# Adaptive-norm transformer with mixed attention, expert retrieval, gated linear attention and FFNs

A Trainium2 kernel in Tile, and a series of changes to it. Each change is traced through the code, then its result is given.

The kernel runs 256 tokens of width 1024 through `first_mix`, `peer`, `hybrid`, `ffn(0)`, `gla` and `ffn(1)`, with tokens held as two blocks `tb` of 128. Weights arrive by DMA on the sync queue; most of those that TensorE multiplies are split into a high and a low part, and each product with a split weight is three TensorE matmuls into PSUM. `accumulate` adds weight blocks into four `acc` banks, two halves for each `tb`; the last `stag` blocks are kept in `held` so that `done(0, ...)` can start while `acc[1]` is still being summed. Data dependences and slot releases are tracked for every tile. `after` adds ordering edges without a semaphore between chosen instructions, mostly TensorE matmuls and transposes.

## The inputs

The reference program's inputs, by name, type and shape:

~~~text
x: float32 [1, 256, 1024]
c: float32 [1, 1024]
w_ada: float32 [1, 1024, 6144]
b_ada: float32 [1, 6144]
g_norm_mix: float32 [1, 1024]
w_in: float32 [1, 1024, 3080]
b_forget: float32 [1, 8]
g_out_fox: float32 [1, 64]
g_out_sb: float32 [1, 64]
w_out: float32 [1, 1024, 1024]
g_norm_ffn: float32 [1, 1024]
w_query: float32 [1, 1024, 2048]
sub_keys: float32 [1, 8, 2, 128, 128]
expert_down: float32 [1, 16384, 1024]
expert_up: float32 [1, 16384, 1024]
g_final: float32 [1024]
hy_w_in_2: float32 [1, 1024, 3072]
diff_lambda_2: float32 [1, 4, 64]
diff_subln_2: float32 [1, 128]
hy_w_out_2: float32 [1, 1024, 1024]
gla_w_in_2: float32 [1, 1024, 3088]
gla_w_gate_up_2: float32 [1, 16, 512]
gla_b_gate_2: float32 [1, 512]
gla_norm_2: float32 [1, 256]
gla_w_out_2: float32 [1, 1024, 1024]
ln_mix_g_2: float32 [2, 1024]
ln_mix_b_2: float32 [2, 1024]
ffn_w1_2: float32 [2, 1024, 4096]
ffn_w2_2: float32 [2, 4096, 1024]
ln_ffn_g_2: float32 [2, 1024]
ln_ffn_b_2: float32 [2, 1024]
~~~

## The kernel

This version passes the check below. Parts that the changes do not touch are left out, as marked.

~~~python
import math
from contextlib import ExitStack
import concourse.bass as bass
from concourse import act_sets
from concourse import mybir
F32 = mybir.dt.float32
F32R = mybir.dt.float32r
BF16 = mybir.dt.bfloat16
U32 = mybir.dt.uint32
U8 = mybir.dt.uint8
AF = mybir.ActivationFunctionType
ALU = mybir.AluOpType
AX = mybir.AxisListType
P = 128
T = 256
D = 1024
KD = 8
NEG = -1e30
ALPHA = 4 ** 0.25
NH_RING = 19
LATE = [None, None] + ["wx"] * 4
NBIG = 10
VD = ()
MS = [0] * 5 + [4, 0, 4] * 3 + [0] * 2
DD = 1
EXP_LN = [s.name for s in act_sets.SETS].index("natural_log_exp_and_others")
_COLS = [("c", 8), ("b_ada", 48), ("g_mix", 8), ("g_ffn", 8), ("g_fox", 1), ("g_sb", 1), ("b_f", 1),
         ("b_gate", 4), ("gla_norm", 2), ("subln", 1), ("mg", 16), ("mb", 16), ("fg", 16), ("fb", 16), ("g_fin", 8)]
_CO = {}
_o = 0
for _n, _w in _COLS:
    _CO[_n] = (_o, _w)
    _o += _w
NCOLS = _o
_CC = [("ident", 128), ("foxm", 128), ("sbm", 128), ("negu", 128), ("ones", 128), ("nones", 128),
       ("iota", 128), ("iota16", 16), ("e8", 8), ("low", 3)]
_KO = {}
_o = 0
for _n, _w in _CC:
    _KO[_n] = (_o, _w)
    _o += _w
NCONST = _o
LEVELS = [64, 32, 16, 8, 4, 2, 1, 0]
class Kern:
    def __init__(self, nc, tc, A):
        self.nc, self.tc, self.A = nc, tc, A
        self.n = 0
        self.rr = 0
        self.turned = []
        self.late = []
    def nm(self, s):
        self.n += 1
        return f"{s}_{self.n}"
    def t(self, pool, shape, dt=F32, tag=None, bufs=None):
        return pool.tile(shape, dt, name=self.nm(tag), tag=tag, **({} if bufs is None else {"bufs": bufs}))
    def pa(self):
        return self.t(self.psa, [P, 512], F32, "a")
    def pg(self):
        return self.t(self.psg, [P, 512], F32, "g")
    def pacc(self):
        return self.t(self.psc, [P, 512], F32, "acc")
    def tap(self, name, idx, ap):
        if name in self.A:
            self.nc.sync.dma_start(idx(self.A[name]), ap)
    def col(self, name, j=0, w=1):
        o, _ = _CO[name]
        return self.cols[:, o + j:o + j + w]
    def cst(self, name):
        o, w = _KO[name]
        return self.const[:, o:o + w]
    def load(self, src, tag="raw", bufs=4):
        raw = self.t(self.pw if tag == "raw" else self.pe, [P, 1024], F32, tag, bufs=bufs)
        self.loaded = self.nc.sync.dma_start(raw, src)
        return raw
    def split(self, raw, lo_eng=None, tag=None, bufs=8):
# ... lines 76 to 82 left out
        if lo_eng is None:
            self.rr += 1
            lo_eng = nc.gpsimd if self.rr % 3 == 0 else nc.vector
        lo_eng.tensor_sub(lo, raw, hi.bitcast(F32))
        return hi, lo
    def wblock(self, src, lo_eng=None, tag=None, bufs=8):
        return self.split(self.load(src), lo_eng, tag, bufs)
    def mm3(self, out, L, R, start, stop):
        mm = self.nc.tensor.matmul
        ins = mm(out, L[0], R[0], start=start, stop=False)
        mm(out, L[0], R[1], start=False, stop=False)
        mm(out, L[1], R[0], start=False, stop=stop)
        return ins
    def feat(self, out, src, X, lo_eng=None):
        hi, lo = self.wblock(src, lo_eng)
        hv = hi.rearrange("p (k n) -> p k n", k=KD)
        lv = lo.rearrange("p (k n) -> p k n", k=KD)
        ins = [self.mm3(out, (hv[:, k, :], lv[:, k, :]), (X[0][:, k, :], X[1][:, k, :]), k == 0, k == KD - 1)
               for k in range(KD)]
        self.last = ins[-1]
        return ins
    def rows(self, acc, W, XT, tb, first, last, halves=(0, 1)):
        mm = self.nc.tensor.matmul
        xh = XT[0][:, tb * P:(tb + 1) * P]
        xl = XT[1][:, tb * P:(tb + 1) * P]
        ops = [(xh, W[0]), (xh, W[1]), (xl, W[0])]
        ins = []
        for i, (x, w) in enumerate(ops):
            for hf in halves:
                ins.append(mm(acc[hf], x, w[:, hf * 512:(hf + 1) * 512], start=first and i == 0, stop=last and i == 2))
        return ins
    def accumulate(self, num, stag, W, X, done, early=0, pin=6, prev=lambda n, tb: ()):
        acc = [[self.pacc() for _ in range(2)] for _ in range(2)]
        held = []
        for n in range(num):
            x = X(n)
            l = n - (num - stag)
            w = W(n, l if l >= 0 else None)
            front = self.rows(acc[0], w, x, 0, n == 0, n == num - 1)
            self.after(front[0], prev(n, 0))
            held.append((n, w, x))
            if early - 1 <= n < num - stag:
                for n, w, x in held:
                    self.after(self.rows(acc[1], w, x, 1, n == 0, n == num - 1)[0], prev(n, 1))
                held = []
        self.turned, self.front = [], front[-1]
        if done:
            done(0, acc[0])
        for hf in range(2):
            for j, (n, w, x) in enumerate(held):
                mm = self.rows(acc[1], w, x, 1, n == 0, n == num - 1, (hf,))[0]
                self.after(mm, prev(n, 1))
                if hf and j == pin:
                    self.after(mm, self.turned)
        if done:
            done(1, acc[1])
        return acc
    def token_major(self, srcs, X, tags=(), done=None, order=None, lo_eng=None, **kw):
        order = order or list(range(len(srcs)))
        def W(n, l):
            return self.wblock(srcs[order[n]], lo_eng, None if l is None else tags[l])
        return self.accumulate(len(srcs), len(tags), W, lambda n: (X[0][:, order[n], :], X[1][:, order[n], :]), done, **kw)
    def head(self, src, X, put, lo_eng=None):
        mm = self.nc.tensor.matmul
        acc = [self.pacc() for _ in range(2)]
        held = []
        for b in range(4):
            W = [w.rearrange("p (k n) -> p k n", k=2) for w in self.wblock(src[b], lo_eng)]
            held.append((b, W))
            if b < 2:
                continue
            for tb in range(2):
                ts = slice(tb * P, (tb + 1) * P)
                for b, W in held:
                    for k in range(2):
                        xh, xl = X[0][:, 2 * b + k, ts], X[1][:, 2 * b + k, ts]
                        mm(acc[tb], xh, W[0][:, k, :], start=b + k == 0, stop=False)
                        mm(acc[tb], xh, W[1][:, k, :], start=False, stop=False)
                        mm(acc[tb], xl, W[0][:, k, :], start=False, stop=b == 3 and k == 1)
            held = []
        for tb in range(2):
            put(tb, acc[tb])
    def rsqrt(self, v, n, r=None):
        nc = self.nc
        y = self.t(self.ps, [P, 8], F32, "rs_y")[:, :n]
        t = self.t(self.ps, [P, 8], F32, "rs_t")[:, :n]
        out = self.t(self.ps, [P, 8], F32, "rs_o")[:, :n]
        nc.scalar.activation(y, v, AF.Ln)
        nc.scalar.activation(y, y, AF.Exp, scale=-0.5)
        nc.vector.tensor_mul(t, y, v)
        z = y
        if r is not None:
            z = self.t(self.ps, [P, 8], F32, "rs_z")[:, :n]
            nc.vector.tensor_mul(z, y, r)
        nc.vector.scalar_tensor_tensor(t, t, -0.5, y, op0=ALU.mult, op1=ALU.mult)
        nc.vector.scalar_tensor_tensor(out, t, 1.5, z, op0=ALU.add, op1=ALU.mult)
        return out
    def xtiles(self):
        return (self.t(self.px, [P, KD, T], F32R, "xh"), self.t(self.px, [P, KD, T], F32R, "xl"))
    def transpose_split(self, X, blocks, tb, ks, a, b=None):
        nc = self.nc
        hi, lo = X
        ts = slice(tb * P, (tb + 1) * P)
        for g in range(0, len(ks), 4):
            tp = self.pg()
            for j in range(g, min(g + 4, len(ks))):
                self.turned.append(nc.tensor.transpose(tp[:, (j - g) * P:(j - g + 1) * P], blocks[j], self.cst("ident")))
            n = min(4, len(ks) - g)
            f = self.t(self.ps, [P, 4, P], F32, "xf", bufs=2)
            for j in range(n):
# ... lines 193 to 207 left out
    def run_late(self):
        for f in self.late:
            f()
        self.late = []
    def cut(self, x):
        return [x[:, k * P:(k + 1) * P] for k in range(KD)]
    def exp_ln_tables(self, prev):
        nc = self.nc
        load = nc.scalar.add_instruction(mybir.InstLoadActFuncSet(
            name=nc.get_next_instruction_name(), ins=[], outs=[], act_func_set_id=EXP_LN))
        self.after(load, prev)
    def after(self, ins, prev):
        for p in prev:
            self.tc.add_manual_dep(ins.ins, p.ins.name, mybir.DependencyInfo(
                mybir.DependencyClass.NoSync, mybir.DependencyReason.DATA), reason="order")
    def rms_rows(self, x, eps, out):
        nc = self.nc
        sq = self.t(self.ps, [P, D], BF16, "junk", bufs=1)
        ss = self.t(self.ps, [P, 1], F32, "ss")
        nc.scalar.activation(sq, x, AF.Square, accum_out=ss)
        v = self.t(self.ps, [P, 1], F32, "v")
        nc.vector.tensor_scalar(v, ss, 1.0 / D, eps, op0=ALU.mult, op1=ALU.add)
        r = self.rsqrt(v, 1)
        nc.vector.tensor_scalar(out, x, r, None, op0=ALU.mult)
    def bcast_row(self, src):
        b = self.t(self.pq, [P, D], F32, "bc", bufs=2)
        self.nc.sync.dma_start(b, src.to_broadcast([P, D]))
        return b
    def run(self, upto=99):
        nc, tc = self.nc, self.tc
        PS = bass.MemoryType.PSUM
        with ExitStack() as es:
            pool = lambda n, bufs, **k: es.enter_context(tc.tile_pool(name=n, bufs=bufs, **k))
# ... lines 241 to 250 left out
            with tc.tile_pool(name="pe", bufs=1) as self.pe:
# ... lines 252 to 255 left out
            with tc.tile_pool(name="pp", bufs=1) as self.pe:
# ... lines 257 to 259 left out
            with tc.tile_pool(name="pq", bufs=1) as self.pq:
                for n, phase in enumerate((self.hybrid, lambda: self.ffn(0), self.gla, lambda: self.ffn(1))):
                    if upto < 3 + n:
                        return
                    with tc.tile_pool(name=f"p{n}", bufs=1) as self.pe:
                        phase()
    def setup(self):
# ... lines 267 to 272 left out
        for tb in range(2):
            x = self.t(self.pr, [P, D], F32, "xr")
            nc.sync.dma_start(x, A["x"][tb * P:(tb + 1) * P, :])
            self.x.append(x)
        self.identb = self.t(self.pc, [P, P], BF16, "identb")
        self.foxmb = self.t(self.pc, [P, P], BF16, "foxmb")
        self.sbmb = self.t(self.pc, [P, P], BF16, "sbmb")
    def mod_steps(self, j, acc, ring=()):
        nc = self.nc
        for k in range(KD):
            w = self.load(self.A["w_ada"][k * P:(k + 1) * P, (j - 2) * 1024:(j - 1) * 1024], *ring)
            if k == 0:
                nc.vector.tensor_scalar(acc, w, self.cs[:, k:k + 1], None, op0=ALU.mult)
            else:
                nc.vector.scalar_tensor_tensor(acc, w, self.cs[:, k:k + 1], acc, op0=ALU.mult, op1=ALU.add)
            yield
    def mod_dot(self, src, out, ring=()):
        w = self.load(src, *ring)
        pr = self.t(self.pe, [P, 1024], F32, "macc", bufs=3)
        self.nc.vector.scalar_tensor_tensor(pr, w, 1.0, self.cb, op0=ALU.mult, op1=ALU.mult, accum_out=out)
    def mtiles(self):
        return [self.t(self.pe, [P, 1024], F32, "macc", bufs=3) for _ in range(3)]
    def mod_affine(self, g, a, b):
        nc = self.nc
        for n, o in ((0, b), (1, a)):
            m = self.t(self.ps, [P, 8], F32, "m8")
            for k in range(KD):
                self.mod_dot(self.A["w_ada_t"][1, k, n], m[:, k:k + 1])
                if k < KD - 1:
                    yield
            bias = self.col("b_ada", 8 * (3 + n), 8)
            if n == 0:
                nc.vector.tensor_tensor(b, m, bias, ALU.add)
            else:
                nc.vector.scalar_tensor_tensor(a, m, 1.0, bias, op0=ALU.add, op1=ALU.add)
                nc.vector.tensor_mul(a, a, self.col(g, 0, 8))
            yield
    def mod_bcast_steps(self, j, out, br, acc, ring=()):
        nc = self.nc
        nc.sync.dma_start(br, self.A["b_ada"][0:1, j * 1024:(j + 1) * 1024].to_broadcast([P, D]))
        for k, _ in enumerate(self.mod_steps(j, acc, ring)):
            if k == KD - 1:
                for hf in range(2):
                    ps = self.pg()
                    nc.tensor.matmul(ps, self.cst("ones"), acc[:, hf * 512:(hf + 1) * 512], start=True, stop=True)
                    nc.vector.tensor_tensor(out[:, hf * 512:(hf + 1) * 512], ps, br[:, hf * 512:(hf + 1) * 512], ALU.add)
            yield
    def first_mix(self):
# ... lines 321 to 332 left out
        for tb in range(2):
            o = self.t(self.pe, [P, D], F32, "xn", bufs=2)
            self.rms_rows(self.x[tb], 1e-6, o)
            xn.append(o)
        nc.vector.tensor_copy(self.identb, self.cst("ident"))
        nc.vector.tensor_copy(self.foxmb, self.cst("foxm"))
        nc.vector.tensor_copy(self.sbmb, self.cst("sbm"))
        xT = self.t(self.pe, [P, KD, T], F32, "xT")
        for tb in range(2):
            for g in range(0, KD, 4):
                tp = self.pacc()
                for j in range(4):
                    nc.tensor.transpose(tp[:, j * P:(j + 1) * P], xn[tb][:, (g + j) * P:(g + j + 1) * P], self.cst("ident"))
                (nc.vector.tensor_copy if g else nc.scalar.copy)(xT[:, g:g + 4, tb * P:(tb + 1) * P],
                                                                 tp.rearrange("p (k t) -> p k t", k=4))
        X = self.xtiles()
        vacc = [[self.pacc() for _ in range(2)] for _ in range(2)]
        quad = [self.pa(), self.pa()]
        sc1 = self.t(self.pe, [P, 8], F32, "sc1")
        nc.vector.tensor_scalar(sc1, self.col("b_ada", 8, 8), 1.0, None, op0=ALU.add)
        vl = []
        for k in range(KD):
            mp = self.t(self.ps, [P, 2], F32, "m2", bufs=3)
            for n in range(2):
                self.mod_dot(A["w_ada_t"][0, k, n], mp[:, n:n + 1], ("wx", 8))
                self.after(self.loaded, vl[k - DD:k - DD + 1] if k >= DD else ())
            ab = self.t(self.pe, [P, 2], F32, "ab", bufs=3)
            nc.vector.tensor_tensor(ab[:, 0:1], mp[:, 0:1], self.col("b_ada", k), ALU.add)
            nc.vector.scalar_tensor_tensor(ab[:, 1:2], mp[:, 1:2], sc1[:, k:k + 1], self.col("g_mix", k),
                                           op0=ALU.add, op1=ALU.mult)
            f = self.t(self.pe, [P, T], F32, "hk", bufs=2)
            nc.scalar.activation(f, xT[:, k, :], AF.Identity, scale=ab[:, 1:2], bias=ab[:, 0:1])
            nc.vector.tensor_copy(X[0][:, k, :], f)
            nc.vector.tensor_sub(X[1][:, k, :], f, X[0][:, k, :].bitcast(F32))
            xk = (X[0][:, k, :], X[1][:, k, :])
            if k % 2 == 0:
                qw = [w.rearrange("p (k q n) -> p k q n", k=2, q=4) for w in self.wblock(A["w_in_q"][k // 2], nc.gpsimd)]
            for q in range(4):
                out = quad[q // 2][:, (q % 2) * T:(q % 2 + 1) * T]
                L = [w[:, k % 2, q, :] for w in qw]
                mm = nc.tensor.matmul
                kw = dict(skip_group_check=True)
                mm(out, L[0], xk[0], start=k == 0 and q % 2 == 0, stop=False, **kw)
                mm(out, L[0], xk[1], start=False, stop=False, **kw)
                mm(out, L[1], xk[0], start=False, stop=k == KD - 1, **kw)
            W = self.wblock(A["w_in_v"][k], nc.vector if k in VD else nc.gpsimd)
            vl.append(self.loaded)
            for tb in range(2):
                self.rows(vacc[tb], W, xk, tb, k == 0, k == KD - 1)
        def qk(ps, scale):
            o = self.t(self.pe, [P, T], F32, "qk", bufs=8)
            if scale is None:
                nc.scalar.copy(o, ps)
            else:
                nc.scalar.mul(o, ps, scale)
            return o
        def ft(i, scale=None):
            ps = self.pa()
            self.feat(ps[:, :T], A["w_in_f"][i], X)
            return qk(ps[:, :T], scale)
        z = self.t(self.pe, [16, T], F32, "fz")
        nc.vector.tensor_scalar(z, quad[0][0:16, :T], self.col("b_f")[0:16], None, op0=ALU.add)
        l = self.t(self.pe, [16, T], F32, "fl")
        nc.scalar.activation(l, z, AF.Abs)
        nc.scalar.activation(l, l, AF.Exp, scale=-1.0)
        nc.scalar.activation(l, l, AF.Ln, bias=1.0)
        nc.vector.scalar_tensor_tensor(z, z, 0.0, l, op0=ALU.min, op1=ALU.subtract)
        Fc = self.t(self.pe, [16, T], F32, "Fc")
        nc.vector.tensor_tensor_scan(Fc, self.cst("ones")[0:16, 0:1].to_broadcast([16, T]), z, 0.0, ALU.mult, ALU.add)
        self.tap("d_lf", lambda o: o, Fc[0:8])
        low = self.cst("low")[0:16]
        Fq = self.t(self.pe, [16, T], F32, "fl")
        Fk = self.t(self.pe, [16, T], F32, "fz")
        nc.vector.tensor_scalar(Fq, Fc, low[:, 0:1], low[:, 1:2], op0=ALU.mult, op1=ALU.add)
        nc.vector.tensor_scalar(Fk, Fc, low[:, 2:3], low[:, 0:1], op0=ALU.mult, op1=ALU.add)
        fq, fk, sq = qk(quad[0][:, T:], 0.125), qk(quad[1][:, :T], None), qk(quad[1][:, T:], 0.125)
        V = []
        for tb in range(2):
            v = self.t(self.pe, [P, D], F32, "V", bufs=2)
            for hf in range(2):
                (nc.vector.tensor_copy if hf else nc.scalar.copy)(v[:, hf * 512:(hf + 1) * 512], vacc[tb][hf])
            V.append(v)
        Y = [self.t(self.pe, [P, KD, T], F32R, f"y{n}") for n in range(2)]
        a2, b2 = (self.t(self.pc, [P, 8], F32, n) for n in ("a2", "b2"))
        gt1 = []
        def mods():
            yield from self.mod_affine("g_ffn", a2, b2)
            gt1.extend(self.mtiles())
            yield from self.mod_bcast_steps(2, *gt1)
        steps = mods()
        for i in range(4):
            o, first = self.pg(), []
            ov = o.rearrange("p (k q h d) -> p k q h d", q=2, k=2, h=2)
            pool = self.pacc if i < 3 else self.pa
            S = self.t(self.pe, [P, 2, 2], F32, "sums", bufs=2)
            for kind in (0, 1):
                if i:
                    a, b = ft(4 * i - 3 + 2 * kind, 0.125), ft(4 * i - 2 + 2 * kind)
                else:
                    a, b = (sq, ft(0)) if kind else (fq, fk)
                for j in range(2):
                    if kind:
                        marks = self.sb_head(2 * i + j, a, b, V, o, pool, first)
                    else:
                        self.fox_head(2 * i + j, a, b, V, Fq, Fk, o, S, pool, self.pacc if i < 3 else self.pa, first)
                    for _ in range(MS[4 * i + 2 * kind + j]):
                        next(steps)
                r = None
                if not kind:
                    r = self.t(self.pe, [P, 4], F32, "sr", bufs=2)
                    nc.vector.reciprocal(r, S.rearrange("p a b -> p (a b)"))
                m = self.t(self.pe, [P, 2, 2, 64], F32, "mix", bufs=3)
                self.head_norm(ov[:, kind], 1e-6, m, r)
                gain = self.col("g_sb" if kind else "g_fox")
                tp = self.pg()
                for tb in range(2):
                    turned = nc.tensor.transpose(tp[:, tb * P:(tb + 1) * P], m[:, tb].rearrange("p h d -> p (h d)"), self.cst("ident"))
                f = self.t(self.ps, [P, 4, P], F32, "xf", bufs=2)[:, :2].rearrange("p a b -> p (a b)")
                nc.scalar.mul(f, tp[:, :T], gain)
                k = i + 4 * kind
                nc.vector.tensor_copy(Y[0][:, k, :], f)
                nc.vector.tensor_sub(Y[1][:, k, :], f, Y[0][:, k, :].bitcast(F32))
        self.X2 = self.xtiles()
        def done(tb, acc):
            x = self.x[tb]
            for hf in range(2):
                sl = slice(hf * 512, (hf + 1) * 512)
                m = self.t(self.pe, [P, 512], F32, "m512", bufs=2)
                nc.vector.tensor_tensor(m, acc[hf], gt1[0][:, sl], ALU.mult)
                nc.vector.tensor_tensor(x[:, sl], m, x[:, sl], ALU.add)
            self.tap("d_x1", lambda o: o[tb * P:(tb + 1) * P, :], x)
            o = self.t(self.pe, [P, D], F32, "xn", bufs=2)
            self.rms_rows(x, 1e-6, o)
            self.transpose_split(self.X2, self.cut(o), tb, range(KD), lambda k: a2[:, k:k + 1], lambda k: b2[:, k:k + 1])
        self.token_major([A["w_out"][k * P:(k + 1) * P, :] for k in range(KD)], Y, LATE, done, [0, 4, 1, 5, 2, 6, 3, 7],
                         prev=lambda n, tb: {'.': [], 'B': marks[0:1], 'C': marks[1:2], 'D': marks[2:3], 'E': [turned], 'F': [self.front] if tb and n > 1 else []}['..BBBBD...DEEFF.'[8 * tb + n]])
    def head_norm(self, o, eps, out, r=None):
        nc = self.nc
# ... lines 471 to 486 left out
    def softmax_rows(self, L, sums, scale=1.0):
        nc = self.nc
        nm = self.t(self.ps, [P, 2], F32, "nm", bufs=4)
        nc.vector.tensor_reduce(nm[:, 0:1], L[:, 0:128], AX.X, ALU.max, negate=True)
        nc.vector.tensor_reduce(nm[:, 1:2], L[:, 128:384], AX.X, ALU.max, negate=True)
        if scale != 1.0:
            nc.vector.tensor_scalar(nm, nm, scale, None, op0=ALU.mult)
        p = self.t(self.pe, [P, 384], F32, "prob", bufs=4)
        nc.scalar.activation(p[:, 0:128], L[:, 0:128], AF.Exp, bias=nm[:, 0:1], scale=scale, accum_out=sums[0])
        nc.scalar.activation(p[:, 128:384], L[:, 128:384], AF.Exp, bias=nm[:, 1:2], scale=scale, accum_out=sums[1])
        return p
    def probs_t(self, p, pool=None):
        nc = self.nc
        tp = (pool or self.pg)()
        for i in range(3):
            nc.tensor.transpose(tp[:, i * P:(i + 1) * P], p[:, i * P:(i + 1) * P], self.cst("ident"))
        pt = self.t(self.pe, [P, 384], F32, "probt", bufs=2)
        nc.vector.tensor_copy(pt, tp[:, 0:384])
        return pt
    def av(self, o, pt, V, c0, w, c, step, first):
        mm = self.nc.tensor.matmul
        kw = dict(skip_group_check=True)
        d = c + step
        ms = [mm(o[:, c:c + w], pt[:, 0:128], V[0][:, c0:c0 + w], start=not first, stop=True, **kw),
              mm(o[:, d:d + w], pt[:, 128:256], V[0][:, c0:c0 + w], start=False, stop=False, **kw),
              mm(o[:, d:d + w], pt[:, 256:384], V[1][:, c0:c0 + w], start=False, stop=True, **kw)]
        if not first:
            first.append(ms.pop(0))
        for m in ms:
            self.after(m, first)
        return m
    def causal_mask(self, L):
        mm = self.nc.tensor.matmul
        mm(L[:, 0:128], self.identb, self.foxmb, start=False, stop=True, skip_group_check=True)
        return mm(L[:, 256:384], self.identb, self.foxmb, start=False, stop=True, skip_group_check=True)
    def fox_head(self, h, fq, fk, V, Fq, Fk, o, S, pool, pt, first):
        mm = self.nc.tensor.matmul
        p0 = 64 * (h % 2)
        q, k = fq[p0:p0 + 64], fk[p0:p0 + 64]
        F = self.t(self.pe, [16, T], F32, "Fh", bufs=2)
        self.nc.gpsimd.tensor_scalar(F, Fk, self.cst("e8")[0:16, h:h + 1], None, op0=ALU.mult)
        L = pool()
        kw = dict(skip_group_check=True)
        mm(L[:, 0:128], q[:, 0:128], k[:, 0:128], start=True, stop=False, **kw)
        mm(L[:, 128:384], q[:, 128:256], k, start=False, stop=False, **kw)
        mm(L[:, 0:128], Fq[:, 0:128], F[:, 0:128], start=False, stop=False, **kw)
        mm(L[:, 128:384], Fq[:, 128:256], F, start=False, stop=False, **kw)
        self.causal_mask(L)
        j = h % 2
        p = self.softmax_rows(L, (S[:, 0, j:j + 1], S[:, 1, j:j + 1]))
        self.av(o, self.probs_t(p, pt), V, 64 * h, 64, 64 * (h % 2), 128, first)
    def sb_head(self, h, sq, sk, V, o, pool, first):
        nc = self.nc
        mm = nc.tensor.matmul
        kw = dict(skip_group_check=True)
        p0 = 64 * (h % 2)
        q, k = sq[p0:p0 + 64], sk[p0:p0 + 64]
        Z = pool()
        mm(Z[:, 0:256], k[:, 0:128], q, start=True, stop=False, **kw)
        mm(Z[:, 256:384], k[:, 128:256], q[:, 128:256], start=False, stop=False, **kw)
        mm(Z[:, 0:128], self.identb, self.sbmb, start=False, stop=False, **kw)
        marks = [mm(Z[:, 256:384], self.identb, self.sbmb, start=False, stop=False, **kw)]
        z = Z[:, 0:384]
        l = self.t(self.pe, [P, 384], F32, "sbl", bufs=3)
        nc.scalar.activation(l, z, AF.Abs)
        nc.scalar.activation(l, l, AF.Exp, scale=-1.0)
        nc.scalar.activation(l, l, AF.Ln, bias=1.0)
        L = self.t(self.pe, [P, 384], F32, "sbL", bufs=3)
        nc.vector.scalar_tensor_tensor(L, z, 0.0, l, op0=ALU.max, op1=ALU.add)
        mm(Z[:, 0:256], self.cst("negu"), L[:, 0:256], start=False, stop=False, **kw)
        mm(Z[:, 256:384], self.cst("negu"), L[:, 256:384], start=False, stop=True, **kw)
        marks.append(mm(Z[:, 128:256], self.cst("nones"), L[:, 256:384], start=False, stop=True, **kw))
        a = self.t(self.pe, [P, 384], F32, "prob", bufs=4)
        nc.scalar.activation(a, z, AF.Exp)
        marks.append(self.av(o, a, V, 512 + 64 * h, 64, 256 + 64 * (h % 2), 128, first))
        return marks
    def top16(self, src, vals, idx):
        nc = self.nc
        w = self.t(self.pe, [P, 256], F32, "w1", bufs=8)[:, :src.shape[1]]
        nc.vector.max(vals[:, 0:8], src)
        nc.vector.max_index(idx[:, 0:8], vals[:, 0:8], src)
        nc.vector.match_replace(w, vals[:, 0:8], src, NEG)
        nc.vector.max(vals[:, 8:16], w)
        nc.vector.max_index(idx[:, 8:16], vals[:, 8:16], w)
# ... lines 571 to 633 left out
    def peer(self):
        nc, A = self.nc, self.A
        X = self.X2
# ... lines 637 to 641 left out
        I = [[self.t(self.pe, [P, P], F32, f"I{p}", bufs=2) for p in range(2)] for _ in range(2)]
        qq = self.t(self.pe, [P, 4, T], F32, "H", bufs=NH_RING)
        def put(tb, ps):
            r = self.t(self.pe, [P, 4, P], F32, "o2", bufs=3)
            nc.scalar.copy(r, ps.rearrange("p (f n) -> p f n", f=4))
            tp = self.pg()
            for j in range(4):
                nc.tensor.transpose(tp[:, j * P:(j + 1) * P], r[:, j, :], self.cst("ident"))
            nc.scalar.copy(qq[:, :, tb * P:(tb + 1) * P], tp.rearrange("p (f t) -> p f t", f=4))
        self.head(A["w_query_h"], X, put, nc.gpsimd)
        for h in range(8):
            if h >= 2:
# ... lines 654 to 656 left out
                for p in range(2):
                    self.feat(ps[:, p * T:(p + 1) * T], A["w_query"][2 * h + p - 4], X, nc.gpsimd)
                nc.scalar.copy(qq[:, 2 * (h % 2):2 * (h % 2) + 2, :].rearrange("p a b -> p (a b)"), ps)
            q = [qq[:, 2 * (h % 2) + p, :] for p in range(2)]
# ... lines 661 to 665 left out
        NG = P // 4
        Hs = {}
        def down(g):
            H = self.t(self.pe, [P, 4, T], F32, "H", bufs=NH_RING)
            Hs[g] = H
            for j in range(2):
                ps = self.pa()
                for n in range(2):
                    self.feat(ps[:, n * T:(n + 1) * T], A["down"][4 * g + 2 * j + n], X,
                              nc.gpsimd if g < NH_RING or n else nc.vector)
                gelu = nc.scalar.activation(H[:, 2 * j:2 * j + 2, :].rearrange("p a b -> p (a b)"), ps, AF.Gelu)
            if g == NG - 1:
                self.exp_ln_tables([gelu])
        Gt = {}
        STAG = 6
        def act(e):
            g = e // 4
            if e % 4 == 0:
                if g and g - 1 + NH_RING < NG:
                    down(g - 1 + NH_RING)
                if g % 2 == 0:
                    G = self.t(self.pe, [P, 16, 8, 16], F32, "gs", bufs=3)
# ... lines 688 to 692 left out
            H, G = Hs[g], Gt[0]
# ... lines 694 to 705 left out
        def W(e, late):
            eng = nc.gpsimd if e // 4 >= NG - NH_RING and e % 2 else nc.vector
            return self.wblock(A["up"][e], eng, None if late is None else "H", NH_RING)
        for g in range(NH_RING):
            down(g)
# ... lines 711 to 713 left out
        self.X3 = self.xtiles()
        def done(tb, acc):
            x = self.x[tb]
            y = self.t(self.pe, [P, D], F32, "H", bufs=NH_RING)
            for hf in range(2):
                sl = slice(hf * 512, (hf + 1) * 512)
                nc.vector.tensor_tensor(y[:, sl], acc[hf], gt2[:, sl], ALU.mult)
                nc.vector.tensor_tensor(y[:, sl], y[:, sl], x[:, sl], ALU.add)
            self.rms_rows(y, 1e-6, x)
            self.transpose_split(self.X3, self.cut(x), tb, range(KD), lambda k: self.col("g_fin", k))
        self.accumulate(P, STAG, W, act, done)
    def residual_norm(self, n, l, final=False):
# ... lines 726 to 729 left out
        X = None if final else self.xtiles()
        gc, bc = ("mg", "mb") if n == 0 else ("fg", "fb")
        def done(tb, acc):
            x = self.x[tb]
            y = self.t(self.pq, [P, D], F32, "y", bufs=2)
            st = self.t(self.ps, [P, 2, 6], F32, "bn")
            for hf in range(2):
                sl = slice(hf * 512, (hf + 1) * 512)
                nc.vector.scalar_tensor_tensor(y[:, sl], x[:, sl], ALPHA, acc[hf], op0=ALU.mult, op1=ALU.add)
                nc.vector.bn_stats(st[:, hf, :], y[:, sl])
            mv = self.t(self.ps, [P, 2], F32, "mv")
# ... lines 741 to 757 left out
            def affine():
                nc.gpsimd.tensor_tensor(x, y, g, ALU.mult)
                nc.gpsimd.tensor_tensor(x, x, b, ALU.add)
                self.tap(("d_xm" if n == 0 else "d_xf") + str(l), lambda o: o[tb * P:(tb + 1) * P, :], x)
            self.late.append(affine)
        return X, done
    def values(self, srcs, X):
        nc = self.nc
        acc = self.token_major(srcs, X, early=3)
        V = []
        for tb in range(2):
            v = self.t(self.pe, [P, D], F32, "V", bufs=2)
            for hf in range(2):
                (nc.vector.tensor_copy if hf else nc.scalar.copy)(v[:, hf * 512:(hf + 1) * 512], acc[tb][hf])
            V.append(v)
        return V
    def rope(self, n, X, tab):
# ... lines 775 to 783 left out
        o = self.t(self.pe, [P, 2, T], F32, "big", bufs=NBIG)
        nc.gpsimd.tensor_tensor(o[:, 0, :], c[:, 0, :], s[:, 1, :], ALU.subtract)
        nc.gpsimd.tensor_tensor(o[:, 1, :], c[:, 1, :], s[:, 0, :], ALU.add)
        return o
    def rope_logits(self, q, k, p0, w, pool):
        mm = self.nc.tensor.matmul
        L = pool()
        kw = dict(skip_group_check=True)
        q, k = q[p0:p0 + w], k[p0:p0 + w]
        for r in range(2):
            mm(L[:, 0:128], q[:, r, 0:128], k[:, r, 0:128], start=r == 0, stop=False, **kw)
            mm(L[:, 128:384], q[:, r, 128:256], k[:, r, :], start=False, stop=False, **kw)
        self.masked = self.causal_mask(L)
        return L
    def hybrid(self):
        nc, A = self.nc, self.A
        X = self.X3
        gf = self.bcast_row(A["g_final"])
        def scale_x():
            for tb in range(2):
                nc.gpsimd.tensor_tensor(self.x[tb], self.x[tb], gf, ALU.mult)
                self.tap("d_x2", lambda o: o[tb * P:(tb + 1) * P, :], self.x[tb])
        self.late.append(scale_x)
        tab = self.t(self.pe, [P, 4, T], F32, "big", bufs=NBIG)
        nc.sync.dma_start(tab.rearrange("p a t -> p (a t)"), A["rope"])
# ... lines 809 to 819 left out
        V = self.values([A["hy_v"][kk] for kk in range(KD)], X)
        Y = [self.t(self.pe, [P, KD, T], F32R, f"y{n}") for n in range(2)]
# ... lines 822 to 835 left out
        for n in range(2):
            q, k = self.rope(8 + 4 * n, X, tm), self.rope(8 + 4 * n + 2, X, tm)
            o, first = self.pg(), []
            S = self.t(self.pe, [P, 2, 2], F32, "S", bufs=2)
            for hh in range(2):
                h = 2 * n + hh
                L = self.rope_logits(q, k, 64 * hh, 64, self.pa if n else self.pacc)
# ... lines 843 to 850 left out
        self.X4, done = self.residual_norm(0, 0)
        turned, masked = self.turned[-1], self.masked
        self.token_major([A["hy_out"][k * P:(k + 1) * P, :] for k in range(KD)], Y, LATE, done,
                         prev=lambda n, tb: {'.': [], 'B': [masked], 'D': [av], 'E': [turned], 'F': [self.front] if tb and n > 1 else []}['..BBBB....DEFF..'[8 * tb + n]])
    def diff_head(self, h, q, k, V, lam, od, first):
        nc = self.nc
        ps, rs = [], []
        for m in range(2):
            L = self.rope_logits(q, k, 32 * ((2 * h + m) % 4), 32, self.pacc)
            s = self.t(self.pe, [P, 2], F32, "dsum", bufs=4)
            ps.append(self.softmax_rows(L, (s[:, 0:1], s[:, 1:2]), scale=0.125))
            nc.vector.reciprocal(s, s)
            rs.append(s)
        nc.vector.tensor_scalar(rs[1], rs[1], lam, None, op0=ALU.mult)
        w = self.t(self.pe, [P, 384], F32, "prob", bufs=4)
# ... lines 866 to 870 left out
    def ffn(self, l):
        nc, A = self.nc, self.A
        X = self.X4
        NF, STAG = 32, 8
        def up(f):
            ps = self.pa()
            self.feat(ps[:, :T], A[f"w1_{l}"][f - 4], X)
            r = self.t(self.pe, [P, T], F32, "fr", bufs=2)
            nc.scalar.activation(r, ps[:, :T], AF.Relu)
            s = self.t(self.pe, [P, T], F32, "fs", bufs=2)
            nc.vector.tensor_tensor(s, r, r, ALU.mult)
            hi = self.t(self.pe, [P, T], F32R, "fh", bufs=STAG + 2)
            lo = self.t(self.pe, [P, T], F32R, "fl2", bufs=STAG + 2)
            nc.scalar.copy(hi, s)
            nc.vector.tensor_sub(lo, s, hi.bitcast(F32))
            return hi, lo
        h4 = [self.t(self.pe, [P, 4, T], F32R, f"h{n}") for n in range(2)]
        def put(tb, ps):
            r = self.t(self.pe, [P, 4, P], F32, "hr", bufs=2)
            nc.scalar.activation(r, ps.rearrange("p (f n) -> p f n", f=4), AF.Relu)
            nc.vector.tensor_tensor(r, r, r, ALU.mult)
            tp = self.pg()
            for j in range(4):
                nc.tensor.transpose(tp[:, j * P:(j + 1) * P], r[:, j, :], self.cst("ident"))
            src = tp.rearrange("p (f t) -> p f t", f=4)
            hi, lo = (t[:, :, tb * P:(tb + 1) * P] for t in h4)
            nc.scalar.copy(hi, src)
            nc.vector.tensor_sub(lo, src, hi.bitcast(F32))
        self.head(A[f"w1h_{l}"], X, put)
        ahead = [(h4[0][:, j, :], h4[1][:, j, :]) for j in range(4)]
        made = [4]
        def h(f):
            if f == 3:
                self.run_late()
            while made[0] < (NF if f >= NF - STAG - 1 else max(f + 2, 6)):
                ahead.append(up(made[0]))
                made[0] += 1
            return ahead[f]
        def W(f, late):
            return self.wblock(A[f"w2_{l}"][f], tag=None if late is None else ("wx", "wy")[late % 2])
        self.X4, done = self.residual_norm(1, l, final=l == 1)
        self.accumulate(NF, STAG, W, h, done, pin=0)
    def gla(self):
        nc, A = self.nc, self.A
        mm = nc.tensor.matmul
        X = self.X4
# ... lines 917 to 932 left out
        V = self.values([A["gla_v"][kk] for kk in range(KD)], X)
        def ft(n):
            ps = self.pa()
            self.feat(ps[:, :T], A["gla_f"][n], X)
            return ps
# ... lines 938 to 954 left out
        Y = [self.t(self.pe, [P, KD, T], F32R, f"y{n}") for n in range(2)]
        gate = [self.t(self.pq, [P, 4, T], F32, "y", bufs=2) for _ in range(2)]
        def gates(kk, prev=()):
            ps = self.pa()
            self.after(self.feat(ps[:, :T], A["gla_r"][kk], X)[0], prev)
            e = self.t(self.pe, [P, T], F32, "ge", bufs=2)
            nc.scalar.activation(e, ps[:, :T], AF.Abs)
            nc.scalar.activation(e, e, AF.Exp, scale=-1.0)
            nc.scalar.activation(e, e, AF.Ln, bias=1.0)
            nc.vector.scalar_tensor_tensor(e, ps[:, :T], 0.0, e, op0=ALU.min, op1=ALU.subtract)
            nc.scalar.activation(e, e, AF.Exp)
            nc.vector.scalar_tensor_tensor(gate[kk // 4][:, kk % 4, :], ps[:, :T], self.col("gla_norm", kk % 2), e,
                                           op0=ALU.mult, op1=ALU.mult)
        for n, s in enumerate(LEVELS):
            if s:
                E = temp()
# ... lines 971 to 976 left out
                Q, K = qx[n % 2], kx[n % 2]
                nc.vector.tensor_tensor(v(Q)[:, :, 1, :], v(q)[:, :, 1, :], v(E)[:, :, 1, :], ALU.mult)
                nc.vector.tensor_tensor(v(K)[:, :, 0, :], v(k)[:, :, 0, :], v(E)[:, :, 0, :], ALU.mult)
            else:
                Q, K = q, k
# ... lines 982 to 990 left out
        E = temp()
# ... lines 992 to 1036 left out
def _constants():
# ... lines 1038 to 1040 left out
    def put(name, v):
        o, w = _KO[name]
        c[:, o:o + w] = v
# ... lines 1044 to 1052 left out
    e8[:16] = np.tile(np.eye(8), (2, 1))
# ... lines 1054 to 1067 left out
    def rope(dim):
        inv = (1.0 / (10000.0 ** (np.arange(0, dim, 2, dtype=np.float32) / np.float32(dim)))).astype(np.float32)
        ang = (np.arange(T, dtype=np.float32)[:, None] * inv[None, :]).astype(np.float32)
        rep = P // (dim // 2)
        return [np.tile(f(ang).astype(np.float32).T, (rep, 1)) for f in (np.cos, np.sin)]
    tables = np.concatenate(rope(64) + rope(128), axis=1)
    return {"const": c, "masks": masks.reshape(P, -1), "rope": np.ascontiguousarray(tables, dtype=np.float32)}
def _layout(i):
    import numpy as np
    i = {k: np.asarray(v) for k, v in i.items()}
    def col(v):
        return np.reshape(v, (-1, P)).T
    def pad(v, n):
        return np.concatenate([v, np.zeros((v.shape[0], n - v.shape[1]), v.dtype)], axis=1)
    def feat(w):
        n = w.shape[1] // P
        return np.ascontiguousarray(w.reshape(KD, P, n, P).transpose(2, 1, 0, 3)).reshape(n, P, KD * P)
    def rows(w):
        return np.ascontiguousarray(w).reshape(-1, P, w.shape[1])
    def heads(w):
        return np.ascontiguousarray(w.reshape(4, 2, P, 512).transpose(0, 2, 1, 3)).reshape(4, P, 1024)
    a = {"x": i["x"][0]}
    vec = {
        "c": col(i["c"][0]), "b_ada": col(i["b_ada"][0]), "g_mix": col(i["g_norm_mix"][0]),
        "g_ffn": col(i["g_norm_ffn"][0]), "g_fox": np.tile(i["g_out_fox"][0], 2)[:, None],
        "g_sb": np.tile(i["g_out_sb"][0], 2)[:, None],
        "b_f": pad(np.tile(i["b_forget"][0], 2)[None, :], P).T, "b_gate": col(i["gla_b_gate_2"][0]),
# ... lines 1095 to 1126 left out
    def halves(t, dim):
        v = t.reshape(D, -1, 2, dim // 2)
        per = P // (dim // 2)
        return [v[:, n:n + per, r, :].reshape(D, P) for n in range(0, v.shape[1], per) for r in range(2)]
# ... lines 1131 to 1151 left out
_OUTS = [((1, T, D), "float32")]
def kernel(**inputs):
# ... lines 1154 to 1160 left out
    for name, a in _layout(inputs).items():
        a = _np.ascontiguousarray(a)
        arrays[f"in_{name}_dram"] = a
        args[name] = nc.dram_tensor(f"in_{name}_dram", a.shape, _mybir.dt.from_np(a.dtype), kind="ExternalInput").ap()
    for i, (shape, dtype) in enumerate(_OUTS):
        dt = _mybir.dt.from_np(_np.dtype(dtype))
        args["out"] = nc.dram_tensor(f"out_{i}_dram", shape, dt, kind="ExternalOutput").ap()
# ... lines 1168 to 1172 left out
~~~

## The check

Each version is built for the chip and then run in the instruction-level simulator with its race detector on. The run must end, and the outputs must be finite and agree with the reference within bounds. A version can fail by a data race (a PSUM bank conflict among them), a semaphore race, a deadlock, NaN or inf, wrong values, a read of memory that it has not written, or a refusal by the build. The simulator fills memory that was never written with NaN and refuses most reads of bytes that still belong to an earlier tile. Tile gives a tile its slot at its first write; tiles of one tag take their slots in the order in which the code first writes them, while other ready work may be reordered; a deadlock over slots is found when the kernel is built.

## Change 1, to the kernel above

~~~diff
--- before.py
+++ after.py
@@ -20,9 +20,6 @@
 NH_RING = 19
 LATE = [None, None] + ["wx"] * 4
 NBIG = 10
-VD = ()
-MS = [0] * 5 + [4, 0, 4] * 3 + [0] * 2
-DD = 1
 EXP_LN = [s.name for s in act_sets.SETS].index("natural_log_exp_and_others")
 _COLS = [("c", 8), ("b_ada", 48), ("g_mix", 8), ("g_ffn", 8), ("g_fox", 1), ("g_sb", 1), ("b_f", 1),
          ("b_gate", 4), ("gla_norm", 2), ("subln", 1), ("mg", 16), ("mb", 16), ("fg", 16), ("fb", 16), ("g_fin", 8)]
@@ -113,7 +110,7 @@
         return ins
     def accumulate(self, num, stag, W, X, done, early=0, pin=6, prev=lambda n, tb: ()):
         acc = [[self.pacc() for _ in range(2)] for _ in range(2)]
-        held = []
+        held, begun = [], []
         for n in range(num):
             x = X(n)
             l = n - (num - stag)
@@ -145,7 +142,7 @@
     def head(self, src, X, put, lo_eng=None):
         mm = self.nc.tensor.matmul
         acc = [self.pacc() for _ in range(2)]
-        held = []
+        held, begun = [], []
         for b in range(4):
             W = [w.rearrange("p (k n) -> p k n", k=2) for w in self.wblock(src[b], lo_eng)]
             held.append((b, W))
@@ -156,10 +153,11 @@
                 for b, W in held:
                     for k in range(2):
                         xh, xl = X[0][:, 2 * b + k, ts], X[1][:, 2 * b + k, ts]
-                        mm(acc[tb], xh, W[0][:, k, :], start=b + k == 0, stop=False)
-                        mm(acc[tb], xh, W[1][:, k, :], start=False, stop=False)
-                        mm(acc[tb], xl, W[0][:, k, :], start=False, stop=b == 3 and k == 1)
+                        begun.append(mm(acc[tb], xh, W[0][:, k, :], start=b + k == 0, stop=False))
+                        begun.append(mm(acc[tb], xh, W[1][:, k, :], start=False, stop=False))
+                        begun.append(mm(acc[tb], xl, W[0][:, k, :], start=False, stop=b == 3 and k == 1))
             held = []
+        self.after(begun[8], self.turned)
         for tb in range(2):
             put(tb, acc[tb])
     def rsqrt(self, v, n, r=None):
@@ -355,7 +353,7 @@
             mp = self.t(self.ps, [P, 2], F32, "m2", bufs=3)
             for n in range(2):
                 self.mod_dot(A["w_ada_t"][0, k, n], mp[:, n:n + 1], ("wx", 8))
-                self.after(self.loaded, vl[k - DD:k - DD + 1] if k >= DD else ())
+                self.after(self.loaded, vl[-1:])
             ab = self.t(self.pe, [P, 2], F32, "ab", bufs=3)
             nc.vector.tensor_tensor(ab[:, 0:1], mp[:, 0:1], self.col("b_ada", k), ALU.add)
             nc.vector.scalar_tensor_tensor(ab[:, 1:2], mp[:, 1:2], sc1[:, k:k + 1], self.col("g_mix", k),
@@ -375,7 +373,7 @@
                 mm(out, L[0], xk[0], start=k == 0 and q % 2 == 0, stop=False, **kw)
                 mm(out, L[0], xk[1], start=False, stop=False, **kw)
                 mm(out, L[1], xk[0], start=False, stop=k == KD - 1, **kw)
-            W = self.wblock(A["w_in_v"][k], nc.vector if k in VD else nc.gpsimd)
+            W = self.wblock(A["w_in_v"][k], nc.gpsimd)
             vl.append(self.loaded)
             for tb in range(2):
                 self.rows(vacc[tb], W, xk, tb, k == 0, k == KD - 1)
@@ -419,7 +417,7 @@
             yield from self.mod_affine("g_ffn", a2, b2)
             gt1.extend(self.mtiles())
             yield from self.mod_bcast_steps(2, *gt1)
-        steps = mods()
+        steps, ahead = mods(), [0] * 5 + [4, 0, 4] * 3 + [0] * 2
         for i in range(4):
             o, first = self.pg(), []
             ov = o.rearrange("p (k q h d) -> p k q h d", q=2, k=2, h=2)
@@ -435,7 +433,7 @@
                         marks = self.sb_head(2 * i + j, a, b, V, o, pool, first)
                     else:
                         self.fox_head(2 * i + j, a, b, V, Fq, Fk, o, S, pool, self.pacc if i < 3 else self.pa, first)
-                    for _ in range(MS[4 * i + 2 * kind + j]):
+                    for _ in range(ahead[4 * i + 2 * kind + j]):
                         next(steps)
                 r = None
                 if not kind:
~~~

The change inlines `VD`, `MS` and `DD` as a fixed `nc.gpsimd`, a local list `ahead` and `vl[-1:]`, and makes `head` record its matmuls in `begun` and order `begun[8]` after `self.turned`. Two things are to be checked: whether every transpose in `self.turned` can run before `begun[8]` with the PSUM slots then free, and whether `vl[-1:]` and `ahead` give the former load edges and step counts.

In `head` one block at one `tb` gives 2 x 3 = 6 matmuls, so `begun[8]` is the third matmul of block 1, `k` 0, on `acc[0]`. `accumulate` empties `self.turned` just before `done(0, acc[0])`, and `transpose_split` fills it, so every entry is traced before `head` starts. The transposes write `g` tiles. `begun[0]` to `begun[8]` write one `acc` tile, and the `g` tiles of `put` are first written later. `first_mix` keeps four `acc` tiles open in `vacc`, so that pool has at least four slots, and the four of the earlier `accumulate` come first. No transpose waits on `head`, and the edge closes no circle.

`vl` grows by one entry at the end of each `k`. At `k` 0 both forms are empty; at `k` of 1 or more its length is `k`, so `vl[k - 1:k]` and `vl[-1:]` name the same load. `ahead` has 5 + 9 + 2 = 16 entries summing to 24. `mod_affine` yields 16 times and `mod_bcast_steps` 8, so no `next(steps)` runs dry.

Verdict: it passes the check.

Result: the version passed the check.

## Change 2, on top of change 1

~~~diff
--- before.py
+++ after.py
@@ -20,6 +20,7 @@
 NH_RING = 19
 LATE = [None, None] + ["wx"] * 4
 NBIG = 10
+TAIL = 4
 EXP_LN = [s.name for s in act_sets.SETS].index("natural_log_exp_and_others")
 _COLS = [("c", 8), ("b_ada", 48), ("g_mix", 8), ("g_ffn", 8), ("g_fox", 1), ("g_sb", 1), ("b_f", 1),
          ("b_gate", 4), ("gla_norm", 2), ("subln", 1), ("mg", 16), ("mb", 16), ("fg", 16), ("fb", 16), ("g_fin", 8)]
@@ -110,14 +111,23 @@
         return ins
     def accumulate(self, num, stag, W, X, done, early=0, pin=6, prev=lambda n, tb: ()):
         acc = [[self.pacc() for _ in range(2)] for _ in range(2)]
-        held, begun = [], []
+        held, begun, tail = [], [], min(TAIL, stag)
         for n in range(num):
             x = X(n)
             l = n - (num - stag)
             w = W(n, l if l >= 0 else None)
-            front = self.rows(acc[0], w, x, 0, n == 0, n == num - 1)
-            self.after(front[0], prev(n, 0))
             held.append((n, w, x))
+            if n < num - tail:
+                front = self.rows(acc[0], w, x, 0, n == 0, n == num - 1)
+                self.after(front[0], prev(n, 0))
+                begun += front
+                if early and n == early - 1:
+                    self.after(begun[6], self.turned)
+            if tail and n == num - 1:
+                for hf in range(2):
+                    for n, w, x in held[-tail:]:
+                        front = self.rows(acc[0], w, x, 0, n == 0, n == num - 1, (hf,))
+                        self.after(front[0], prev(n, 0))
             if early - 1 <= n < num - stag:
                 for n, w, x in held:
                     self.after(self.rows(acc[1], w, x, 1, n == 0, n == num - 1)[0], prev(n, 1))
~~~

The change holds back the `acc[0]` matmuls of the last `min(TAIL, stag)` blocks in `accumulate`, issues them one half at a time, and with `early` orders `begun[6]` after `self.turned`. Two things are to be checked: whether every block reaches each half of `acc[0]` exactly once for every `stag` and `early`, and whether the held weight tiles and the `begun[6]` edge leave an order that the slots allow.

With `early` 0 the flush empties `held` for each `n < num - stag`, so at `n == num - 1` it has the last `stag` blocks, and `tail` is at most `stag`. For `w_out`, `num` 8 and `stag` 6 give `tail` 4: blocks 0 to 3 feed both halves at once, blocks 4 to 7 once per `hf`. In `values`, `stag` 0 gives `tail` 0: all eight blocks pass `n < num - tail`, and `if tail and` skips the slice. An `early` that delays the flush only leaves more in `held`. The inner loop rebinds `n` but ends on `num - 1`. Each half gets every block once.

The `acc[1]` loop after `done(0, acc[0])` reads all held weights anyway, so none lives longer, and no `W` call follows the tail. In `values` `early` is 3: at `n` 2 `begun` has 18 entries, and `begun[6]` opens block 1. `self.turned` then holds only transposes traced before this call, whose `g` tiles and inputs come from earlier code. The edge closes no circle.

Verdict: it passes the check.

Result: the version passed the check.

## Change 3, on top of change 1

~~~diff
--- before.py
+++ after.py
@@ -20,6 +20,7 @@
 NH_RING = 19
 LATE = [None, None] + ["wx"] * 4
 NBIG = 10
+TAIL = 4
 EXP_LN = [s.name for s in act_sets.SETS].index("natural_log_exp_and_others")
 _COLS = [("c", 8), ("b_ada", 48), ("g_mix", 8), ("g_ffn", 8), ("g_fox", 1), ("g_sb", 1), ("b_f", 1),
          ("b_gate", 4), ("gla_norm", 2), ("subln", 1), ("mg", 16), ("mb", 16), ("fg", 16), ("fb", 16), ("g_fin", 8)]
@@ -115,9 +116,17 @@
             x = X(n)
             l = n - (num - stag)
             w = W(n, l if l >= 0 else None)
-            front = self.rows(acc[0], w, x, 0, n == 0, n == num - 1)
-            self.after(front[0], prev(n, 0))
             held.append((n, w, x))
+            if n < num - TAIL:
+                begun += self.rows(acc[0], w, x, 0, n == 0, False)
+                self.after(begun[6 * n], prev(n, 0))
+                if early and n == early - 1:
+                    self.after(begun[6], self.turned)
+            if n == num - 1:
+                for hf in range(2):
+                    for n, w, x in held[-TAIL:]:
+                        front = self.rows(acc[0], w, x, 0, n == 0, n == num - 1, (hf,))
+                        self.after(front[0], prev(n, 0))
             if early - 1 <= n < num - stag:
                 for n, w, x in held:
                     self.after(self.rows(acc[1], w, x, 1, n == 0, n == num - 1)[0], prev(n, 1))
~~~

The change holds back the `acc[0]` matmuls of the last `TAIL` blocks in `accumulate`, issues them from `held` one half at a time, and with `early` orders `begun[6]` after `self.turned`. Two things are to be checked: whether the transposes in `self.turned` can all precede `begun[6]`, and whether `held[-TAIL:]` contains all of the last `TAIL` blocks at `n == num - 1` for every `stag` and `early`.

`rows` returns 3 x 2 = 6 matmuls for a block, so `begun[6]` opens block 1. `values` passes `early=3`; at `n` 2 `begun` has 18 entries, and `self.turned` holds only transposes traced before this call, with `g` tiles first written earlier. They can all precede `begun[6]`.

In `values`, `tags` is empty, so `stag` is 0, and `num` is 8. The direct branch `n < num - TAIL` gives `acc[0]` blocks 0 to 3. The flush test `early - 1 <= n < num - stag` is 2 <= n < 8: at `n` 2 it consumes blocks 0 to 2 and clears `held`, and at 3, 4, 5 and 6 it consumes and clears one block each, for `acc[1]` only. At `n` 7 `held` contains block 7 alone, so `held[-TAIL:]` yields one block.

`acc[0]` thus sums blocks 0, 1, 2, 3 and 7, which is 640 of 1024 terms, while `acc[1]` gets all eight. Block 0 starts the banks, so no unwritten data appears. `V[0]`, tokens 0 to 127, is wrong in `hybrid` and `gla`, and the output follows it.

Verdict: it gives wrong values.

Result: the version gave wrong values.

~~~text
output 0 (1, 256, 1024): relative error 8.987e-01 (under 2e-2 is asked for); farthest at (0, 42, 324): 1.4041134119033813 for -3.7724287509918213
~~~
